# A change to a kernel

A Trainium2 kernel in Tile. Each change is traced through the code before it is run; then its result is given, and at the end why.

## The inputs

From the reference program:

~~~python
D_MODEL = 1024
BATCH = 1
SEQ = 512
DEPTH = 1
N_META = 16
HG_HEADS = 4
HG_HEAD_DIM = 128
D_HG = HG_HEADS * HG_HEAD_DIM
HG_CHUNK = 64
D_LRU = D_MODEL
LRU_BLOCKS = 8
LRU_BLOCK = D_LRU // LRU_BLOCKS
CONV_WIDTH = 4
LRU_C = 8.0
N_GROUPS = 4
EXPERTS_PER_GROUP = 8
N_EXPERTS = N_GROUPS * EXPERTS_PER_GROUP
TOP_K = 2
D_EXPERT = 512
MOE_BLOCK = 512
EPS = 1e-6
SPLIT_SIZES = (D_HG, D_HG, D_HG, D_HG, D_LRU, D_LRU, D_MODEL, D_MODEL)
D_IN = sum(SPLIT_SIZES)
kernel_name = "hybrid_hgrn2_rglru_hmoe_block"
_drawn_inputs = setup_inputs
def setup_inputs(seed: int = 0) -> dict:
    key = jax.random.key(seed)
    ks = jax.random.split(key, 26)
    f32 = jnp.float32
    nrm = lambda k, shape, scale: jax.random.normal(k, shape, f32) * scale
    u = jax.random.uniform(ks[13], (DEPTH, D_LRU), f32, minval=0.9, maxval=0.999)
    a0 = u ** (1.0 / LRU_C)
    return {
        "x": nrm(ks[0], (BATCH, SEQ, D_MODEL), 1.0),
        "meta_tokens": nrm(ks[1], (N_META, D_MODEL), 1.0),
        "norm1_g": 1.0 + nrm(ks[2], (DEPTH, D_MODEL), 0.02),
        "w_in": nrm(ks[3], (DEPTH, D_MODEL, D_IN), D_MODEL ** -0.5),
        "hg_lower_bounds": nrm(ks[4], (DEPTH + 1, D_HG), 0.1),
        "hg_norm_g": 1.0 + nrm(ks[5], (DEPTH, D_HG), 0.02),
        "conv_w": nrm(ks[6], (DEPTH, CONV_WIDTH, D_LRU), CONV_WIDTH ** -0.5),
        "conv_b": nrm(ks[7], (DEPTH, D_LRU), 0.01),
        "lru_w_r": nrm(ks[8], (DEPTH, LRU_BLOCKS, LRU_BLOCK, LRU_BLOCK), LRU_BLOCK ** -0.5),
        "lru_b_r": nrm(ks[9], (DEPTH, D_LRU), 0.01),
        "lru_w_i": nrm(ks[10], (DEPTH, LRU_BLOCKS, LRU_BLOCK, LRU_BLOCK), LRU_BLOCK ** -0.5),
        "lru_b_i": nrm(ks[11], (DEPTH, D_LRU), 0.01),
        "lru_lambda": jnp.log(a0) - jnp.log1p(-a0),
        "w_up_a": nrm(ks[14], (DEPTH, D_HG, D_MODEL), D_HG ** -0.5),
        "w_up_b": nrm(ks[15], (DEPTH, D_LRU, D_MODEL), D_LRU ** -0.5),
        "w_out": nrm(ks[16], (DEPTH, D_MODEL, D_MODEL), D_MODEL ** -0.5),
        "norm2_g": 1.0 + nrm(ks[17], (DEPTH, D_MODEL), 0.02),
        "w_group": nrm(ks[18], (DEPTH, D_MODEL, N_GROUPS), D_MODEL ** -0.5),
        "b_group": nrm(ks[19], (DEPTH, N_GROUPS), 0.01),
        "w_router": nrm(ks[20], (DEPTH, N_GROUPS, D_MODEL, EXPERTS_PER_GROUP), D_MODEL ** -0.5),
        "b_router": nrm(ks[21], (DEPTH, N_GROUPS, EXPERTS_PER_GROUP), 0.01),
        "w_gate": nrm(ks[22], (DEPTH, N_EXPERTS, D_MODEL, D_EXPERT), D_MODEL ** -0.5),
        "w_up": nrm(ks[23], (DEPTH, N_EXPERTS, D_MODEL, D_EXPERT), D_MODEL ** -0.5),
        "w_down": nrm(ks[24], (DEPTH, N_EXPERTS, D_EXPERT, D_MODEL), D_EXPERT ** -0.5),
        "final_g": 1.0 + nrm(ks[25], (D_MODEL,), 0.02),
    }
def setup_inputs(seed=0):
    import zlib
    import numpy as np
    out = dict(_drawn_inputs(seed))
    spreads = {}
    factors = {'hg_norm_g': 3.196,
     'lru_b_r': 64.0,
     'lru_b_i': 56.368,
     'b_group': 10.487,
     'b_router': 11.679,
     'final_g': 7.865,
     'norm2_g': 3.02}
    for name, (base, spread) in spreads.items():
        noise = np.random.default_rng([zlib.crc32(name.encode()), seed]).standard_normal(out[name].shape)
        drawn = base * np.exp(spread * noise) if base else spread * noise
        out[name] = __import__('jax').numpy.asarray(drawn.astype(out[name].dtype))
    for name, factor in factors.items():
        out[name] = (out[name] * factor).astype(out[name].dtype)
    return out
~~~

## The kernel

This version passes the check below. Parts that the changes do not touch are left out, as marked.

~~~python
import math
from contextlib import ExitStack
import concourse.bass as bass
import concourse.tile as tile
from concourse import mybir
from concourse._compat import with_exitstack
F32 = mybir.dt.float32
F32R = mybir.dt.float32r
BF16 = mybir.dt.bfloat16
I32 = mybir.dt.int32
U8 = mybir.dt.uint8
U32 = mybir.dt.uint32
AF = mybir.ActivationFunctionType
OP = mybir.AluOpType
AX = mybir.AxisListType
T = 512
M = 16
N = T + M
D = 1024
KD = D // 128
H = 4
NB = 8
NE = 32
FE = 512
CAP = 64
EPS = 1e-6
BIG = 3.0e38
PARTS = ((0, 256), (256, 528))
PARTS4 = ((0, 256), (252, 528))
NLATE = 9
EV1, EV2 = 2, 5
LEVELS = (64, 32, 16, 8, 4, 2, 1)
@with_exitstack
def hybrid_block_kernel(ctx: ExitStack, tc: tile.TileContext, x, meta, norm1_g, w_in, hg_lb,
                        hg_norm_g, conv_w, conv_b, w_r, b_r, w_i, b_i, lam, w_up_a, w_up_b,
                        w_out, norm2_g, w_group, b_group, w_router, b_router, w_gate, w_up,
                        w_down, final_g, out):
    nc = tc.nc
    PE, ACT, DVE, POOL, SP = nc.tensor, nc.scalar, nc.vector, nc.gpsimd, nc.sync
    x2, out2 = x[0], out[0]
    w_in2, wua, wub, wout2 = w_in[0], w_up_a[0], w_up_b[0], w_out[0]
    const = ctx.enter_context(tc.tile_pool(name="const", bufs=1))
    psum = ctx.enter_context(tc.tile_pool(name="psum", bufs=8, space=bass.MemoryType.PSUM))
    big = ctx.enter_context(tc.tile_pool(name="big", bufs=1))
    misc = ctx.enter_context(tc.tile_pool(name="misc", bufs=1, side="right"))
    dram = ctx.enter_context(tc.tile_pool(name="dram", bufs=1, space=bass.MemoryType.DRAM))
    free = []
    pool_of = {}
    seq = [0]
    def add_slots(pool, names):
        for n in names:
            pool_of[n] = pool
            free.append(n)
    def uniq(name):
        seq[0] += 1
        return f"{name}_{seq[0]}"
    def slot(shape, dtype, name):
        s = free.pop(0)
        return pool_of[s].tile(shape, dtype, name=uniq(name), tag=s), s
    def give(*ss):
        free.extend(ss)
    def ms(tag, shape, dtype, name):
        return misc.tile(shape, dtype, name=uniq(name), tag="m" + tag)
    def ps(shape, name, dtype=F32):
        return psum.tile(shape, dtype, name=name, tag="ps")
    def bc_row(ap1d, n):
        return bass.AP(tensor=ap1d.tensor, offset=ap1d.offset, ap=[[0, 128], [1, n]])
    def split(hi, lo, src, he, le):
        if he is ACT:
            ACT.activation(hi, src, AF.Copy)
        else:
            he.tensor_copy(hi, src)
        le.tensor_sub(lo, src, hi.bitcast(F32))
    ident = const.tile([128, 128], F32, name="ident")
    tri = const.tile([128, 128], BF16, name="tri")
    mhalf = const.tile([128, 4], F32, name="mhalf")
    DVE.memset(mhalf, -0.5)
    epsc = const.tile([128, 1], F32, name="epsc")
    DVE.memset(epsc, EPS)
    warm = const.tile([128, 1], F32, name="warm")
    ACT.activation(warm, epsc, AF.Square)
    def rms_scale(dst, ss, n):
        ACT.activation(dst, ss, AF.Identity, scale=1.0 / n, bias=epsc[:dst.shape[0]])
        POOL.tensor_tensor(dst, dst, mhalf[:dst.shape[0], :dst.shape[1]], op=OP.pow)
    add_slots(big, [f"s{i}" for i in range(13)])
    raw_slots = [free.pop(0) for _ in range(2)]
    hl_slots = [free.pop(0) for _ in range(3)]
    cnt = {"raw": 0, "hl": 0}
    def raw_tile(shape, src):
        s = raw_slots[cnt["raw"] % 2]
        cnt["raw"] += 1
        t_ = big.tile(shape, F32, name=uniq("raw"), tag=s)
        srcs = src if isinstance(src, list) else [src]
        n = shape[1] // len(srcs)
        for i, a in enumerate(srcs):
            SP.dma_start(t_[:, n * i:n * i + n], a)
        return t_
    def hl_tile(shape, src, he, le):
        s = hl_slots[cnt["hl"] % 3]
        cnt["hl"] += 1
        t_ = big.tile([shape[0], 2] + list(shape[1:]), F32R, name=f"hl{cnt['hl']}", tag=s)
        split(t_[:, 0], t_[:, 1], src, he, le)
        return t_[:, 0], t_[:, 1]
    class Weights:
        def __init__(self):
            self.seq, self.raw, self.ready = [], [], []
            self.ri = 0
        def columns(self, src, c0, he, le):
            K = src.shape[0]
            self.seq.append((src[:, c0:c0 + 256].rearrange("(k p) c -> p k c", p=128),
                             [128, K // 128, 256], [slice(0, 128), slice(128, 256)], he, le))
        def rows(self, src, r0, he, le):
            n = src.shape[1]
            self.seq.append((src[r0:r0 + 256].rearrange("(k p) c -> p k c", p=128),
                             [128, 2, n], [slice(0, n // 2), slice(n // 2, n)], he, le))
        def blocks(self, srcs, b0, he, le):
            self.seq.append(([src[b0:b0 + 2].rearrange("b i j -> i b j") for src in srcs],
                             [128, 2 * len(srcs), 128], [slice(0, 128)], he, le))
        def load(self):
            if self.ri < len(self.seq):
                src, shape, cuts, he, le = self.seq[self.ri]
                self.ri += 1
                t_ = raw_tile(shape, src)
                self.raw += [(t_[:, :, c], he, le) for c in cuts]
        def prep(self):
            if not self.raw:
                self.load()
            if self.raw:
                src, he, le = self.raw.pop(0)
                self.ready.append(hl_tile(list(src.shape), src, he, le))
            if len(self.raw) < 2:
                self.load()
        def next(self):
            while len(self.ready) < 1:
                self.prep()
            return self.ready.pop(0)
    W = Weights()
    for h in (0, 2):
        for base in (512, 1024, 0, 1536):
            W.columns(w_in2, base + 128 * h, ACT, POOL)
    for b in range(0, NB, 2):
        W.columns(w_in2, 2048 + 128 * b, ACT, POOL)
        W.columns(w_in2, 3072 + 128 * b, ACT, POOL)
        W.blocks([w_r[0], w_i[0]], b, ACT, POOL)
    for j in range(0, KD, 2):
        he = DVE if j else ACT
        W.columns(w_in2, 4096 + 128 * j, he, POOL)
        if 0 < j < KD - 2:
            W.rows(wout2, 128 * (j - 2), DVE, POOL)
        W.columns(wua, 128 * j, he, POOL)
        W.columns(w_in2, 5120 + 128 * j, he, POOL)
        W.columns(wub, 128 * j, he, POOL)
    for j in (KD - 4, KD - 2):
        W.rows(wout2, 128 * j, DVE, POOL)
    def dense(outs, cols_, nk, aH, aL, w_=None):
        wh, wl = w_ or W.next()
        for k in range(nk):
            if k == nk // 2 and len(W.ready) < 2:
                W.prep()
            for w, a in ((wh, aH), (wh, aL), (wl, aH)):
                for o, (c0, c1) in zip(outs, cols_):
                    PE.matmul(o[:, :c1 - c0], w[:, k, :], hsl(a, k, c0, c1),
                              start=(k == 0 and w is wh and a is aH),
                              stop=(k == nk - 1 and w is wl))
            yield
    def proj(all_tokens, use, parts=PARTS, w=None):
        if all_tokens:
            pp = [ps([128, b - a], "pj") for a, b in parts]
            yield from dense(pp, parts, KD, hnH, hnL)
            use(pp)
        else:
            p_ = ps([128, 512], "pj")
            yield from dense([p_], [(M, N)], KD, hnH, hnL, w)
            use(p_)
    def interleave(main, sides, every):
        sides = list(sides)
        n = 0
        for _ in main:
            n += 1
            if sides and n % every == 0:
                g_ = sides.pop(0)
                if next(g_, "end") != "end":
                    sides.append(g_)
        return sides
    def open_tmp(name):
        g_ = tc.tile_pool(name=name, bufs=1, side="right", reuse_waits="tile")
        return g_, g_.__enter__()
    tp, tmp = open_tmp("start")
    jp = tmp.tile([128, 128], I32, name="jp")
    POOL.iota(jp, pattern=[[1, 128]], base=0, channel_multiplier=-1)
    DVE.tensor_scalar(ident, jp, 0.0, None, op0=OP.is_equal)
    DVE.tensor_scalar(tri, jp, 0.0, None, op0=OP.is_gt)
    hnH, hnL, hn_s = [], [], []
    for i in range(2):
        a, s = slot([128, 4, N], F32R, "hnH")
        b, s2 = slot([128, 4, N], F32R, "hnL")
        hnH.append(a)
        hnL.append(b)
        hn_s += [s, s2]
    def hsl(lst, k, a, b):
        return lst[k // 4][:, k % 4, a:b]
    g1row = tmp.tile([1, D], F32, name="g1row")
    ACT.dma_start(g1row, norm1_g)
    ones1 = tmp.tile([1, 128], F32, name="ones1")
    DVE.memset(ones1, 1.0)
    rows = tmp.tile([84, 128], F32, name="rows")
    xt = []
    for i in range(5):
        t_ = tmp.tile([128, D], F32, name="xt", bufs=5)
        xt.append(t_)
        if i == 0:
            SP.dma_start(t_[:M], meta)
            SP.dma_start(t_[M:], x2[:128 - M])
        else:
            SP.dma_start(t_[:min(128, N - 128 * i)], x2[128 * i - M:min(128 * i - M + 128, N - M)])
        if i == 1:
            W.load()
    g1p = [ps([128, 512], "g1p") for _ in range(2)]
    for q in range(2):
        PE.matmul(g1p[q], ones1, g1row[:, 512 * q:512 * q + 512], start=True, stop=True)
    R = {}
    r0 = 0
    for nm, src, n in (("hgg", hg_norm_g[0], 4), ("lb0", hg_lb[0], 4), ("lb1", hg_lb[1], 4),
                       ("cw", conv_w[0].rearrange("a b -> (a b)"), 32), ("cb", conv_b[0], 8),
                       ("br", b_r[0], 8), ("bi", b_i[0], 8), ("lam", lam[0], 8)):
        SP.dma_start(rows[r0:r0 + n], src.rearrange("(a b) -> a b", b=128))
        R[nm] = (r0, r0 + n)
        r0 += n
    rs1, hn1 = [], []
    def stats1(i):
        n = min(128, N - 128 * i)
        ss = tmp.tile([128, 1], F32, name="ss1", bufs=5)
        sq = tmp.tile([128, D], F32, name="sq", bufs=1)
        ACT.activation(sq[:n], xt[i][:n], AF.Square, accum_out=ss[:n])
        rs = tmp.tile([128, 1], F32, name="rs1", bufs=5)
        rms_scale(rs[:n], ss[:n], D)
        rs1.append(rs)
    def norm1(i):
        n = min(128, N - 128 * i)
        hn = tmp.tile([128, D], F32, name="hn", bufs=3)
        for q in range(2):
            DVE.scalar_tensor_tensor(hn[:n, 512 * q:512 * q + 512], xt[i][:n, 512 * q:512 * q + 512], rs1[i][:n],
                                     g1p[q][:n], op0=OP.mult, op1=OP.mult)
        hn1.append(hn)
    def columns1(i):
        n = min(128, N - 128 * i)
        c0 = 128 * i
        for q in range(2):
            p = ps([128, 4, 128], "pT")
            for k in range(4):
                PE.transpose(p[:, k, :n], hn1[i][:n, (4 * q + k) * 128:(4 * q + k + 1) * 128], ident[:n, :n])
            ACT.activation(hnH[q][:, :, c0:c0 + n], p[:, :, :n], AF.Copy)
            DVE.tensor_sub(hnL[q][:, :, c0:c0 + n], p[:, :, :n], hnH[q].bitcast(F32)[:, :, c0:c0 + n])
    pp, w2 = {}, []
    def first(j, i, passes=(0, 1, 2)):
        c0, c1 = PARTS[i]
        if (j, i) not in pp:
            pp[j, i] = ps([128, 272], "pj")
        for n in passes:
            w, a = ((0, hnH), (0, hnL), (1, hnH))[n]
            for k in range(KD):
                PE.matmul(pp[j, i][:, :c1 - c0], w2[j][w][:, k], hsl(a, k, c0, c1), start=(k == 0 and n == 0),
                          stop=(k == KD - 1 and n == 2))
    order = tc.manual_schedule(engines={PE.engine, DVE.engine, ACT.engine, POOL.engine})
    order.__enter__()
    stats1(0)
    stats1(1)
    norm1(0)
    norm1(1)
    w2.append(W.next())
    columns1(0)
    columns1(1)
    first(0, 0)
    stats1(2)
    norm1(2)
    stats1(3)
    columns1(2)
    w2.append(W.next())
    norm1(3)
    stats1(4)
    first(1, 0, (0, 1))
    norm1(4)
    columns1(3)
    columns1(4)
    W.prep()
    first(1, 0, (2,))
    first(0, 1)
    first(1, 1)
    order.__exit__(None, None, None)
    pp = [[pp[j, i] for i in range(2)] for j in range(2)]
    cols = const.tile([128, r0], F32, name="cols")
    p = ps([128, 512], "pc")
    PE.transpose(p[:, :r0], rows[:r0], ident[:r0, :r0])
    DVE.tensor_copy(cols, p[:, :r0])
    def col(nm, i=None):
        a, b = R[nm]
        return cols[:, a:b] if i is None else cols[:, a + i:a + i + 1]
    lbt = const.tile([128, 5, 4], F32, name="lbt")
    LB = lbt[:, 0]
    DVE.tensor_max(lbt[:, 2], col("lb0"), col("lb1"))
    DVE.tensor_sub(lbt[:, 3], col("lb0"), lbt[:, 2])
    DVE.tensor_sub(lbt[:, 4], col("lb1"), lbt[:, 2])
    ACT.activation(lbt[:, 3:5], lbt[:, 3:5], AF.Exp)
    DVE.tensor_add(lbt[:, 2], lbt[:, 3], lbt[:, 4])
    DVE.reciprocal(lbt[:, 2], lbt[:, 2])
    DVE.tensor_mul(LB, lbt[:, 3], lbt[:, 2])
    FA, FB, NFA = lbt[:, 1], lbt[:, 2], lbt[:, 3]
    DVE.tensor_scalar(FA, LB, -0.5, 0.5, op0=OP.mult, op1=OP.add)
    DVE.tensor_add(FB, LB, FA)
    DVE.tensor_scalar(NFA, FA, -1.0, None, op0=OP.mult)
    hb = const.tile([128, 16], F32, name="hb")
    DVE.tensor_scalar(hb, cols[:, R["br"][0]:R["bi"][1]], 0.5, None, op0=OP.mult)
    spt = const.tile([128, 6, 8], F32, name="spt")
    C4, NC4, y_, s_, s2_, a_ = (spt[:, i] for i in range(6))
    DVE.tensor_scalar(a_, col("lam"), -1.0, 0.0, op0=OP.mult, op1=OP.max)
    DVE.scalar_tensor_tensor(y_, col("lam"), -1.0, col("lam"), op0=OP.mult, op1=OP.min)
    ACT.activation(y_, y_, AF.Exp)
    DVE.tensor_scalar(s_, y_, 2.0, None, op0=OP.add)
    DVE.reciprocal(s_, s_)
    DVE.tensor_mul(s_, s_, y_)
    DVE.tensor_mul(s2_, s_, s_)
    DVE.tensor_scalar(y_, s2_, 1.0 / 17, 1.0 / 15, op0=OP.mult, op1=OP.add)
    for n in (13, 11, 9, 7, 5, 3, 1):
        DVE.tensor_mul(y_, y_, s2_)
        DVE.tensor_scalar(y_, y_, 1.0 / n, None, op0=OP.add)
    DVE.tensor_mul(y_, y_, s_)
    DVE.scalar_tensor_tensor(C4, y_, 2.0, a_, op0=OP.mult, op1=OP.add)
    DVE.tensor_scalar(C4, C4, 4.0, None, op0=OP.mult)
    DVE.tensor_scalar(NC4, C4, -1.0, None, op0=OP.mult)
    nln2 = const.tile([128, 2], F32, name="nln2")
    DVE.memset(nln2[:, 1:], 2.0 ** -60)
    DVE.memset(nln2[:, :1], -math.log(2.0))
    nln2, tiny = nln2[:, :1], nln2[:, 1:]
    tp.__exit__(None, None, None)
    tp, tmp = open_tmp("hgrn")
    def tw(name, shape=(128, N), dtype=F32):
        return tmp.tile(list(shape), dtype, name=uniq(name), tag="tw", bufs=7)
    rmask = tmp.tile([128, N], F32, name="rmask")
    POOL.memset(rmask, 1.0)
    for c in range(4):
        POOL.memset(rmask[:, M + 128 * c:M + 128 * c + 1], 0.0)
    ones64 = tw("ones64", [128, 64])
    POOL.memset(ones64, 1.0)
    lmask = tmp.tile([128, 7, 4, 64], U8, name="lmask")
    for li, m in enumerate(LEVELS):
        nb = 64 // m
        m1 = tw("m1", [128, 64])
        POOL.affine_select(out=m1, in_=ones64, pattern=[[-2 * m, nb], [0, m]],
                           compare_op=OP.is_ge, fill=0.0, base=0, channel_multiplier=1)
        POOL.affine_select(out=m1, in_=m1, pattern=[[2 * m, nb], [0, m]],
                           compare_op=OP.is_ge, fill=0.0, base=m - 1, channel_multiplier=-1)
        DVE.tensor_copy(lmask[:, li], m1[:, None, :].to_broadcast([128, 4, 64]))
    oaH, s = slot([128, 4, T], F32R, "oaH")
    oaL, s2 = slot([128, 4, T], F32R, "oaL")
    oa_s = [s, s2]
    G, Kk, SO, QT, VT = {}, {}, {}, {}, {}
    def use_f(h):
        def f(pp):
            sg = tw("sg")
            kk = tmp.tile([128, N], F32, name="kk", bufs=4)
            for (a, b), p_ in zip(PARTS, pp):
                ACT.activation(sg[:, a:b], p_[:, :b - a], AF.Tanh, scale=0.5)
            DVE.tensor_scalar(kk, sg, NFA[:, h:h + 1], FA[:, h:h + 1], op0=OP.mult, op1=OP.add)
            ACT.activation(sg, sg, AF.Ln, scale=FA[:, h:h + 1], bias=FB[:, h:h + 1])
            G[h] = tmp.tile([128, N], F32, name="g", bufs=4)
            DVE.tensor_tensor_scan(G[h], rmask, sg, 0.0, op0=OP.mult, op1=OP.add)
            Kk[h] = kk
        return f
    def use_q(h):
        def f(p_):
            QT[h] = tmp.tile([128, T], F32, name="qT", bufs=4)
            ACT.activation(QT[h], p_, AF.Copy)
        return f
    def use_v(h):
        def f(pp):
            VT[h] = tmp.tile([128, N], F32, name="vT", bufs=2)
            for (a, b), p_ in zip(PARTS, pp):
                DVE.tensor_copy(VT[h][:, a:b], p_[:, :b - a])
        return f
    def use_og(h):
        def f(p_):
            SO[h] = tmp.tile([128, T], F32, name="so", bufs=2)
            ACT.activation(SO[h], p_, AF.Tanh, scale=0.5)
            POOL.tensor_scalar(SO[h], SO[h], 1.0, 0.5, op0=OP.add, op1=OP.mult)
        return f
    def head_proj(h, kinds):
        for mk, al in kinds:
            for hh in (h, h + 1):
                yield from proj(al, mk(hh))
    FVQ = ((use_f, True), (use_v, True), (use_q, False))
    OG = ((use_og, False),)
    def hgrn_head(h):
        g = G[h]
        kk, qT, vT = Kk[h], QT[h], VT[h]
        gr = g[:, M:]
        E, Z = {}, {}
        def halves(ap, m):
            v_ = ap.rearrange("p (b u i) -> p b u i", u=2, i=m)
            return v_[:, :, 0, :], v_[:, :, 1, :]
        def decay(li):
            if li >= len(LEVELS):
                return
            m = LEVELS[li]
            e = E[li] = tw("e", [128, T])
            eL, eU = halves(e, m)
            if m > 1:
                gL, gU = halves(gr, m)
                ref = gL[:, :, m - 1:m].to_broadcast([128, T // (2 * m), m])
                DVE.tensor_sub(eL, ref, gL)
                DVE.tensor_sub(eU, gU, ref)
                ACT.activation(e, e, AF.Exp)
            else:
                gL, gU = halves(gr, m)
                DVE.tensor_sub(eU, gU, gL)
                ACT.activation(eU, eU, AF.Exp)
        def weigh(li):
            if li >= len(LEVELS):
                return
            m = LEVELS[li]
            z = Z[li] = tw("z", [128, T])
            zL, zU = halves(z, m)
            eL, eU = halves(E.pop(li), m)
            if m > 1:
                DVE.tensor_mul(zL, halves(kk[:, M:], m)[0], eL)
            else:
                DVE.tensor_copy(zL, halves(kk[:, M:], m)[0])
            DVE.tensor_mul(zU, halves(qT, m)[1], eU)
        decay(0)
        kh = tw("kh")
        for c in range(4):
            a, b = (0, M) if c == 0 else (M + 128 * (c - 1), M + 128 * c)
            ACT.activation(kh[:, a:b], g[:, a:b], AF.Exp, scale=-1.0, bias=g[:, b - 1:b])
        weigh(0)
        decay(1)
        v = tmp.tile([128, 5, 128], F32, name="v", bufs=2)
        pv = ps([128, 4, 128], "pv")
        for c in range(4):
            PE.transpose(pv[:, c], vT[:, M + 128 * c:M + 128 * (c + 1)], ident)
        DVE.tensor_mul(kh[:, :M + 384], kh[:, :M + 384], kk[:, :M + 384])
        DVE.tensor_copy(v[:, 1:5], pv)
        yield
        sc = tmp.tile([128, 4, 128], F32, name="sc", bufs=2)
        pd = ps([128, 4, 128], "pd")
        for c in range(4):
            PE.matmul(pd[:, c], kk[:, M + 128 * c:M + 128 * (c + 1)], qT[:, 128 * c:128 * (c + 1)],
                      start=True, stop=True)
        DVE.tensor_tensor(sc, pd, ident[:, None, :].to_broadcast([128, 4, 128]), op=OP.mult)
        weigh(1)
        decay(2)
        qg = tmp.tile([128, T], F32, name="qg", bufs=2)
        ACT.activation(qg, gr, AF.Exp)
        ge = tmp.tile([128, 4], F32, name="gend", bufs=2)
        DVE.tensor_copy(ge, qg.rearrange("p (c t) -> p c t", t=128)[:, :, 127])
        yield
        pk = ps([128, 4, 128], "pk")
        PE.transpose(pk[:M, 0], kh[:, :M], ident)
        for c in range(1, 4):
            PE.transpose(pk[:, c], kh[:, M + 128 * (c - 1):M + 128 * c], ident)
        kt = tmp.tile([128, 4, 128], F32, name="kt", bufs=2)
        ACT.activation(kt[:M, 0], pk[:M, 0], AF.Copy)
        ACT.activation(kt[:, 1:4], pk[:, 1:4], AF.Copy)
        pm = ps([128, 128], "pm")
        PE.transpose(pm[:M], vT[:, :M], ident)
        ACT.activation(v[:M, 0], pm[:M], AF.Copy)
        DVE.tensor_mul(qg, qT, qg)
        yield
        S = []
        pl = None
        for li, m in enumerate(LEVELS):
            if li % 2 == 0:
                pl = ps([128, 2, 4, 64], "pl")
            z = Z.pop(li)
            for c in range(4):
                zc = z[:, 128 * c:128 * (c + 1)]
                PE.matmul(pl[:, li % 2, c], zc, halves(zc, m)[1], start=True, stop=True)
            if li < 4:
                pS = ps([128, 128], "pS")
                n = M if li == 0 else 128
                PE.matmul(pS, kt[:n, li], v[:n, li], start=True, stop=True)
                st = tmp.tile([128, 128], F32, name="st", bufs=8)
                if li == 0:
                    DVE.tensor_copy(st, pS)
                else:
                    DVE.scalar_tensor_tensor(st, S[-1], ge[:, li - 1:li], pS,
                                             op0=OP.mult, op1=OP.add)
# ... lines 486 to 496 left out
        ss = tmp.tile([128, 4], F32, name="ss2", bufs=2)
        sq = tmp.tile([128, 128], F32, name="sq2", bufs=2)
        for c in range(4):
            ACT.activation(sq, po[:, c], AF.Square, accum_out=ss[:, c:c + 1])
        rs = tmp.tile([128, 4], F32, name="rs2", bufs=2)
        rms_scale(rs, ss, 128)
        on = tw("on", [128, 4, 128])
        DVE.tensor_tensor(on, po, rs[:, :, None].to_broadcast([128, 4, 128]), op=OP.mult)
        yield
        yield
# ... lines 507 to 510 left out
        DVE.scalar_tensor_tensor(o32, pt.rearrange("p c t -> p (c t)"), col("hgg", h), SO[h],
                                 op0=OP.mult, op1=OP.mult)
        split(oaH[:, h], oaL[:, h], o32, ACT, POOL)
        yield
    def chain(*gs):
        for g_ in gs:
            yield from g_
# ... lines 518 to 525 left out
    def add_ob():
        for lst, nm in ((obH, "obH"), (obL, "obL")):
            t_, s = slot([128, 4, T], F32R, nm)
            lst.append(t_)
            ob_s.append(s)
    add_ob()
    sides = [hgrn_head(2), hgrn_head(3)]
    def end_heads():
        for g_ in sides:
            run(g_)
        sides.clear()
        tp.__exit__(None, None, None)
        late = ctx.enter_context(tc.tile_pool(name="late", bufs=1, side="right", reuse_waits="tile"))
        add_slots(late, [f"t{i}" for i in range(NLATE)])
    def lru():
# ... lines 541 to 543 left out
        gp = tc.tile_pool(name="gelu", bufs=1, reuse_waits="tile")
        pool_of["g"] = gp.__enter__()
        for b0 in range(0, NB, 2):
            bs = (b0, b0 + 1)
            XC = ms("AH"[b0 // 2 % 2], [128, 2, N], F32, "xc")
            RR = ms("C", [128, 2, N], F32, "r")
            TH = ms("D", [128, 2, N], F32, "th")
            GE = (ms("E", [128, 2, T], F32, "ge") if b0 % 4 else
                  pool_of["g"].tile([128, 2, T], F32, name=uniq("ge"), tag="g"))
            XH = {}
            WG = []
# ... lines 555 to 569 left out
            def gates(b):
                xh, i = XH[b], b - b0
                r, th = RR[:, i], TH[:, i]
                for gi, dst in enumerate((r, iv)):
                    pg = [ps([128, 272], "pg") for _ in PARTS]
                    for w, a in ((0, 0), (0, 1), (1, 0)):
                        for (c0, c1), p_ in zip(PARTS, pg):
                            PE.matmul(p_[:, :c1 - c0], WG[w][:, 2 * gi + i], xh[:, a, c0:c1], start=(w == 0 and a == 0), stop=(w == 1))
                    for (c0, c1), p_ in zip(PARTS, pg):
                        ACT.activation(dst[:, c0:c1], p_[:, :c1 - c0], AF.Tanh, scale=0.5, bias=hb[:, 8 * gi + b:8 * gi + b + 1])
                ACT.activation(th, r, AF.Tanh, scale=C4[:, b:b + 1], bias=C4[:, b:b + 1])
                DVE.scalar_tensor_tensor(XC[:, i], iv, 1.0, XC[:, i], op0=OP.add, op1=OP.mult)
            def use_ly(b):
                def f(p_):
                    c, ge = math.sqrt(2 / math.pi), GE[:, b - b0]
                    ACT.activation(ge, p_, AF.Square, scale=math.sqrt(0.044715 * c))
                    DVE.scalar_tensor_tensor(ge, ge, c, p_, op0=OP.add, op1=OP.mult)
                    ACT.activation(ge, ge, AF.Tanh)
                    DVE.scalar_tensor_tensor(ge, ge, 1.0, p_, op0=OP.add, op1=OP.mult)
                return f
# ... lines 590 to 595 left out
            yield from proj(False, use_ly(b0))
            w_ly = W.next()
            WG += W.next()
            gates(b0)
            yield
# ... lines 601 to 604 left out
            def finish(b0=b0, bs=bs, XC=XC, RR=RR, TH=TH, GE=GE):
# ... lines 606 to 609 left out
                if b0 == 4:
                    end_heads()
                    add_ob()
                for i, b in enumerate(bs):
                    av, u, ge = RR[:, i], TH[:, i], GE[:, i]
                    ACT.activation(av, av, AF.Exp, scale=NC4[:, b:b + 1], bias=NC4[:, b:b + 1])
# ... lines 616 to 623 left out
        late2 = ctx.enter_context(tc.tile_pool(name="late2", bufs=1, reuse_waits="tile"))
        add_slots(late2, ["u0"])
    n = 0
    for _ in chain(head_proj(2, OG), lru()):
        n += 1
        if sides and n % EV2 == 0:
            g_ = sides.pop(0)
            if next(g_, "end") != "end":
                sides.append(g_)
    h32 = []
    for i in range(2):
        t_, s = slot([128, 2, D], F32, "h")
        h32.append(t_)
        SP.dma_start(t_, x2[256 * i:256 * (i + 1)].rearrange("(t p) d -> p t d", p=128))
    def tk(lst, t, a=0, b=D):
        return lst[t // 2][:, t % 2, a:b]
    mg_s = [free.pop(0) for _ in range(2)]
    EW = [(w[0].rearrange("e (p k) c -> p e k c", p=128), nk) for w, nk in ((w_gate, 8), (w_up, 8), (w_down, 4))]
    last_p = NE // 2 - 1
    CUTS = [[(e, e + 1, k, k + 4, 0, 512) for k in (0, 4) for e in (0, 1)]] * 2 + \
        [[(e, e + 1, k, k + 2, 0, 1024) for k in (0, 2) for e in (0, 1)]]
    pieces, pieces0 = [], []
    for p_ in range(last_p + 1):
        for m in range(3):
            cuts = CUTS[m]
            if p_ == 0 and m == 0:
                cuts = cuts[:2]
                pieces0 = [(0, 0, 0, 2, k, k + 1, 0, 512) for k in range(4, 8)]
            if p_ == last_p and m == 2:
                cuts = [(0, 2, k, k + 1, c, c + 512) for c in (0, 512) for k in range(4)]
            pieces += [(m, p_) + c for c in cuts]
    at = {}
    nxt = [0]
    def note(tab, t_, s, cut):
        e0, e1, k0, k1, c0, c1 = cut
        for e in range(e0, e1):
            for k in range(k0, k1):
                for c in range(c0, c1, 512):
                    tab[e, k, c] = (t_[:, e - e0, k - k0, c - c0:c - c0 + 512], s)
    def fetch(t_, s, piece):
        m, p, e0, e1, k0, k1, c0, c1 = piece
        SP.dma_start(t_, EW[m][0][:, 2 * p + e0:2 * p + e1, k0:k1, c0:c1])
        note(at.setdefault((m, p), {}), t_, s, piece[2:])
    def prefetch(n=len(pieces)):
        while n and nxt[0] < len(pieces) and free:
            n -= 1
            piece = pieces[nxt[0]]
            nxt[0] += 1
            e0, e1, k0, k1, c0, c1 = piece[2:]
            t_, s = slot([128, e1 - e0, k1 - k0, c1 - c0], F32, "wx")
            fetch(t_, s, piece)
    def weight(tab, e, k, c0):
        return tab[e, k, c0][0]
    def take(m, p):
        tab = at.pop((m, p))
        return tab, sorted({s for _, s in tab.values() if s})
    def gate(dst):
        got = []
        run(proj(False, got.append))
        ACT.activation(dst, got[0], AF.Sigmoid)
    def up(nk, aH, aL):
        p_ = ps([128, 512], "pj")
        run(dense([p_], [(0, T)], nk, aH, aL))
        return p_
    def out_proj(mg):
        for half in range(2):
            wh, wl = W.next()
            W.prep()
            for t in range(4):
                p_ = ps([128, 512], "po2")
                for k in range(2):
                    for a, w in ((0, wh), (0, wl), (1, wh)):
                        PE.matmul(p_, mg[:, a, k, 128 * t:128 * t + 128], w[:, k, :],
                                  start=(k == 0 and a == 0 and w is wh), stop=(k == 1 and a == 1))
                hs = tk(h32, t, 512 * half, 512 * half + 512)
                DVE.tensor_add(hs, hs, p_)
    def merge():
        prev = None
        for jj in range(KD // 2):
# ... lines 703 to 716 left out
            if jj == KD // 2 - 1:
                give(*hn_s)
                prefetch()
            else:
                prefetch(1)
            for i in range(2):
                DVE.tensor_mul(gB[:, i], gB[:, i], up(KD, obH, obL))
                DVE.tensor_add(gA[:, i], gA[:, i], gB[:, i])
                split(mg[:, 0, i], mg[:, 1, i], gA[:, i], ACT, POOL)
            prev, before = mg, prev
        return before, prev
    def big_or_late(s, shape, dtype, name):
        return pool_of[s].tile(shape, dtype, name=uniq(name), tag=s)
    mg2, mg = merge()
    g2k = const.tile([128, 8], F32, name="g2k")
    SP.dma_start(g2k, norm2_g[0].rearrange("(p k) -> p k", k=8))
    gf8 = const.tile([8, 128], F32, name="gf8")
# ... lines 734 to 740 left out
    brow = const.tile([128, 40], F32, name="brow")
# ... lines 742 to 749 left out
    iota1 = const.tile([128, CAP], F32, name="iota1")
    POOL.iota(iota1, pattern=[[1, CAP]], base=1, channel_multiplier=0, allow_small_or_imprecise_dtypes=True)
    iotau = const.tile([128, NE], U32, name="iotau")
    POOL.iota(iotau, pattern=[[1, NE]], base=0, channel_multiplier=0)
    onesb = const.tile([128, 128], BF16, name="onesb")
    DVE.memset(onesb, 1.0)
    rt = ms("D", [128, 1020], F32, "rt")
    nrt = [0]
    def rtile(shape):
        n = math.prod(shape)
        nrt[0] += n
        names = "abcd"[:len(shape)]
        return rt[:, nrt[0] - n:nrt[0]].rearrange(f"p ({' '.join(names)}) -> p {' '.join(names)}",
                                                  **dict(zip(names, shape)))
    LG = rtile([4, 40])
    SEL = const.tile([128, 4, NE], BF16, name="SEL")
    TAB = const.tile([128, 4, NE // 2, 12], BF16, name="TAB")
    RS = const.tile([128, 2, 4], F32, name="RS")
    def tt(n, nm, dtype=F32):
        return const.tile([128] + (n if isinstance(n, list) else [n]), dtype, name=nm, bufs=1)
    HD = dram.tile([T, D], F32, name="HD")
    def norm2(t):
        ACT.dma_start(HD[128 * t:128 * t + 128], tk(h32, t))
        sq = ms("E", [128, D], F32, "sqh")
        ACT.activation(sq, tk(h32, t), AF.Square, accum_out=RS[:, 0, t:t + 1])
        rms_scale(RS[:, 1, t:t + 1], RS[:, 0, t:t + 1], D)
    def transposed(t):
        hT = ms("ACFG"[t], [128, 8, 128], F32, "hT")
        hv = tk(h32, t).rearrange("p (j k) -> p k j", k=8)
        for q in range(2):
            p_ = ps([128, 4, 128], "pT")
            for k in range(4):
                PE.transpose(p_[:, k], hv[:, 4 * q + k, :], ident)
            ACT.activation(hT[:, 4 * q:4 * q + 4], p_, AF.Copy)
        return hT
    TV = [[rtile([4, 8]), rtile([4, 8]).bitcast(U32)] for _ in range(2)]
    og, ml, O12 = rtile([4, 4]), rtile([4, 4, 8]), rtile([4, 2, NE])
    def top(vals, t, lvl):
        v, i_ = (a[:, t] for a in TV[lvl])
        DVE.max(v, vals)
        DVE.max_index(i_, v, vals)
        return i_
    lgT, two = rtile([2, 128]), rtile([40])
    DVE.tensor_add(two, ident[:, :40], ident[:, 64:104])
    def logits(t, hT):
        pl = ps([128, 512], "plg")
        for k in range(8):
            u = 64 * (k % 2)
            PE.matmul(pl[u:u + 64, :128], wr[:, k], hT[:, k], start=(k < 2), stop=(k >= 6))
        DVE.tensor_copy(lgT[:, t % 2], pl[:, :128])
        return pl
    def choose(t, pl):
        PE.matmul(pl[:, 128:168], lgT[:, t % 2], two, start=True, stop=True)
        DVE.scalar_tensor_tensor(LG[:, t], pl[:, 128:168], RS[:, 1, t:t + 1], brow, op0=OP.mult, op1=OP.add)
        gi = top(LG[:, t, 0:8], t, 0)
        DVE.tensor_tensor(og[:, t], iotau[:, :4], gi[:, 0:1].to_broadcast([128, 4]), op=OP.not_equal)
        DVE.scalar_tensor_tensor(ml[:, t], og[:, t][:, :, None].to_broadcast([128, 4, 8]), -BIG,
                                 LG[:, t, 8:].rearrange("p (g e) -> p g e", g=4), op0=OP.mult, op1=OP.add)
        ei = top(ml[:, t].rearrange("p g e -> p (g e)"), t, 1)
        DVE.tensor_tensor(O12[:, t], iotau[:, None, :].to_broadcast([128, 2, NE]),
                          ei[:, 0:2][:, :, None].to_broadcast([128, 2, NE]), op=OP.is_equal)
        DVE.tensor_add(SEL[:, t], O12[:, t, 0], O12[:, t, 1])
    def ranks(t, pr):
        for i in range(t + 1):
            PE.matmul(pr[:, t], tri if i == t else onesb, SEL[:, i], start=(i == 0), stop=(i == t))
        DVE.scalar_tensor_tensor(RK[:, t], pr[:, t], 1.0, SEL[:, t], op0=OP.add, op1=OP.mult)
    def weights():
        (gv, _), (ev, _) = TV
        ex, w = rtile([4, 6]), rtile([3, 4])
        tabf = lgT.rearrange("p a b -> p (a b)")
        tb = tabf.rearrange("p (t a c) -> p t a c", t=4, c=4)
        POOL.iota(tb[:, :, :, 3], pattern=[[128, 4], [0, NE // 2]], base=-2 * T, channel_multiplier=1,
                  allow_small_or_imprecise_dtypes=True)
        DVE.tensor_tensor(ex[:, :, :4], LG[:, :, 0:4], gv[:, :, 0:1].to_broadcast([128, 4, 4]), op=OP.subtract)
# ... lines 824 to 835 left out
        TV_ = TAB.rearrange("p t a (c i) -> p (t a) c i", i=3)
# ... lines 837 to 840 left out
    def onehots(oh, rk, ts=range(4)):
        for t in ts:
            DVE.tensor_tensor(oh[:, t].rearrange("p (e s) -> p e s", e=2),
                              iota1[:, None, :].to_broadcast([128, 2, CAP]),
                              rk[:, t][:, :, None].to_broadcast([128, 2, CAP]),
                              op=OP.is_equal)
    def by_slot(p, rows):
# ... lines 848 to 850 left out
        sw = const.tile([128, 4], F32, name="sw", bufs=3)
        DVE.tensor_reduce(sw, pw[:, :12].rearrange("p (c i) -> p c i", i=3), axis=AX.X, op=OP.add)
        DVE.tensor_scalar(sw[:, 3:4], sw[:, 3:4], 2.0 * T, None, op0=OP.add)
        if rows:
            idx = const.tile([128, 1], I32, name="idx", bufs=1)
            DVE.tensor_copy(idx, sw[:, 3:4])
            POOL.indirect_dma_start(XG, None, HD[:], bass.IndirectOffsetOnAxis(ap=idx, axis=0),
                                    bounds_check=T - 1, oob_is_err=False)
        DVE.tensor_copy(sw[CAP:, 0:1], sw[CAP:, 1:2])
        return sw
    def token_onehots(i, sw):
        oht = OHT[:, i]
        DVE.tensor_scalar(oht, iotat, sw[:, 3:4], None, op0=OP.is_equal)
        return oht
    def operand():
        xv = XG.rearrange("s (p k) -> s k p", k=8)
        for q in range(2):
            p_ = ps([128, 4, 128], "pxs")
            for k in range(4):
                PE.transpose(p_[:, k], xv[:, 4 * q + k], ident)
            gains(q, p_)
    def gains(q, p_):
        DVE.tensor_tensor(XS[:, 4 * q:4 * q + 4], p_,
                          g2k[:, 4 * q:4 * q + 4][:, :, None].to_broadcast([128, 4, 128]), op=OP.mult)
    def up_proj(w2, name):
        p_ = ps([128, FE], name)
        for k in range(8):
            for e in range(2):
                PE.matmul(p_[CAP * e:CAP * e + CAP], XS[:, k, CAP * e:CAP * e + CAP],
                          weight(w2, e, k, 0), start=(k == 0), stop=(k == 7))
        return p_
    def glu(pg, pu, sw):
        ACT.activation(HG, pg, AF.Silu, scale=sw[:, 2:3])
        DVE.scalar_tensor_tensor(HG, pu, sw[:, 2:3], HG, op0=OP.mult, op1=OP.mult)
    def hidden_T():
        pt = ps([128, 4, 128], "pht")
        hv = HG.rearrange("s (p k) -> s k p", k=4)
        for k in range(4):
            PE.transpose(pt[:, k], hv[:, k], ident)
        ACT.activation(HT, pt.rearrange("p f s -> p (f s)"), AF.Copy)
    def down_steps(p_, w2, half, ks):
        for k in ks:
            for e in range(2):
                PE.matmul(p_[CAP * e:CAP * e + CAP], HT[:, 128 * k + CAP * e:128 * k + CAP * e + CAP],
                          weight(w2, e, k, 512 * half), start=(k == 0), stop=(k == 3))
    def down_proj(w2, half, sw):
        p_ = ps([128, 512], "py")
        down_steps(p_, w2, half, range(4))
        yh = Y[half][:, 0]
        ACT.activation(yh, p_, AF.Copy, scale=sw[:, 0:1])
        DVE.scalar_tensor_tensor(Y[half][:, 1], p_, sw[:, 0:1], yh.bitcast(F32), op0=OP.mult, op1=OP.subtract)
    def combine(oht, half):
        for t in range(4):
            p_ = ps([128, 512], "pcb")
            for i in range(2):
                PE.matmul(p_, oht[:, 128 * t:128 * t + 128], Y[half][:, i],
                          start=(i == 0), stop=(i == 1))
            hs = tk(h32, t, 512 * half, 512 * half + 512)
            DVE.tensor_add(hs, hs, p_)
    def ahead(p):
        onehots(OH, RK[:, :, 2 * p:2 * p + 2])
        return by_slot(p, True)
# ... lines 913 to 916 left out
    prefetch()
    wo = [W.next() for _ in range(2)]
    order = tc.manual_schedule(engines={PE.engine, DVE.engine})
    order.__enter__()
    hts, pls = [], []
    OHI = ms("B", [128, 1024], F32, "OHI")
    OH = OHI[:, :256].bitcast(BF16).rearrange("p (t s) -> p t s", t=4)
    iotat = OHI[:, 256:768]
    RK = OHI[:, 768:896].rearrange("p (t e) -> p t e", t=4)
    POOL.iota(iotat, pattern=[[1, T]], base=0, channel_multiplier=0, allow_small_or_imprecise_dtypes=True)
    def last(t, half):
        p_ = ps([128, 512], "po2")
        wh, wl = wo[half]
        for k in range(2):
            for a, w in ((0, wh), (0, wl), (1, wh)):
                PE.matmul(p_, mg[:, a, k, 128 * t:128 * t + 128], w[:, k, :],
                          start=(k == 0 and a == 0 and w is wh), stop=(k == 1 and a == 1))
        hs = tk(h32, t, 512 * half, 512 * half + 512)
        DVE.tensor_add(hs, hs, p_)
    def early(t):
        norm2(t)
        hts.append(transposed(t))
    def slots0(t):
        ranks(t, pr)
        onehots(OH0, RK[:, :, 0:2], [t])
    def dispatch(t, half):
        PE.matmul(px[half], OH0[:, t], tk(h32, t, 512 * half, 512 * half + 512), start=(t == 0), stop=(t == 3))
# ... lines 944 to 979 left out
    XG = ms("A", [128, D], F32, "XG")
    ACT.activation(XG[:, :512], px[0], AF.Copy)
    DVE.tensor_copy(XG[:, 512:], px[1])
    XS = ms("C", [128, 8, 128], F32, "XS")
# ... lines 984 to 989 left out
    def feed(m, p, f):
        tab, ss = take(m, p)
        r = f(tab)
        if (m, p) == (2, last_p - 2):
            gfb_s.append(ss.pop())
        give(*ss)
        prefetch()
        return r
    for p in range(last_p + 1):
        if 0 < p < last_p:
            onehots(OH, RK[:, :, 2 * p + 2:2 * p + 4])
        pg = feed(0, p, lambda w2: up_proj(w2, "pgt"))
        if p == 0:
            OHT = ms("D", [128, 2, 512], F32R, "OHT")
            Y = [ms(c, [128, 2, 512], F32R, "Y") for c in "EF"]
            HG_ = ms("G", [128, 2, 512], F32, "HG")
            HG, HT = HG_[:, 0], HG_[:, 1]
# ... lines 1007 to 1020 left out
        if p == last_p:
            for half in range(2):
                combine(back, half)
        pu = feed(1, p, lambda w2: up_proj(w2, "put"))
        glu(pg, pu, sw)
        if 0 < p < last_p:
# ... lines 1027 to 1029 left out
        if p < last_p:
            operand()
            feed(2, p, lambda w2: [down_proj(w2, half, sw) for half in range(2)])
        back = oht
        if p == 0:
            rm = const.tile([128, 1], F32, name="rm")
# ... lines 1036 to 1038 left out
            rr = const.tile([1, 8], F32, name="rr")
# ... lines 1040 to 1042 left out
            rounds = const.tile([1, 1], I32, name="rounds")
# ... lines 1044 to 1048 left out
    SS = tt([3, 4], "ssf")
    down_proj(wd, 0, sw)
    py = ps([128, 512], "py")
    down_steps(py, wd, 1, range(2))
    combine(back, 0)
    for t in range(4):
        ACT.activation(sq, tk(h32, t, 0, 512), AF.Square, accum_out=SS[:, 0, t:t + 1])
        ACT.activation(SS[:, 0, t:t + 1], SS[:, 0, t:t + 1], AF.Identity, scale=1.0 / D, bias=epsc)
        POOL.tensor_tensor(u0[:, t], tk(h32, t, 0, 512), gfb[:, :512], op=OP.mult)
    down_steps(py, wd, 1, range(2, 4))
    y1, oh1 = HG, back.bitcast(F32)
    DVE.tensor_scalar(y1, py, sw[:, 0:1], None, op0=OP.mult)
    for t in range(4):
# ... lines 1062 to 1064 left out
        ACT.activation(sq, hs, AF.Square, accum_out=SS[:, 1, t:t + 1])
        rs = SS[:, 2, t:t + 1]
        ACT.activation(rs, SS[:, 1, t:t + 1], AF.Identity, scale=1.0 / D, bias=SS[:, 0, t:t + 1])
        POOL.tensor_tensor(rs, rs, mhalf[:, :1], op=OP.pow)
    for t in range(4):
        o, hs, rs = outs[t][0], tk(h32, t, 512), SS[:, 2, t:t + 1]
        if t < 3:
            ACT.activation(o[:, :512], u0[:, t], AF.Copy, scale=rs)
        DVE.scalar_tensor_tensor(o[:, 512:], hs, rs, gfb[:, 512:], op0=OP.mult, op1=OP.mult)
        if t == 3:
            DVE.tensor_scalar(o[:, :512], u0[:, t], rs, None, op0=OP.mult)
        SP.dma_start(out2[128 * t:128 * t + 128], o)
    give(*ss_, s, s2, *gfb_s, *[s for _, s in outs])
    order.__exit__(None, None, None)
    nr = nc.values_load(rounds[0:1, 0:1], min_val=0, max_val=T // CAP - 1)
    with tc.If(nr > 0):
        XG = ms("A", [128, D], F32, "XG")
        POOL.memset(XG, 0.0)
        DVE.tensor_scalar(RK, RK, float(-CAP), None, op0=OP.add)
        with tc.For_i(0, nr):
            with tc.For_i(0, NE // 4) as i4:
                for i in range(2):
# ... lines 1087 to 1089 left out
                    tabs, ss = [], []
                    for (w, nk), cuts in zip(EW, CUTS):
                        tabs.append({})
                        for cut in cuts:
                            e0, e1, k0, k1, _, c1 = cut
                            t_, s = slot([128, e1 - e0, k1 - k0, c1], F32, "wx")
                            SP.dma_start(t_, w[:, bass.ds(i4 * 4 + 2 * i + e0, e1 - e0), k0:k1, :])
                            ss.append(s)
                            note(tabs[-1], t_, s, cut)
                    glu(up_proj(tabs[0], "pgt"), up_proj(tabs[1], "put"), sw)
                    hidden_T()
# ... lines 1101 to 1114 left out
        for t in range(4):
            sq, s = slot([128, D], F32, "sqf")
            o, s2 = slot([128, D], F32, "o")
            ACT.activation(sq, tk(h32, t), AF.Square, accum_out=SS[:, 0, t:t + 1])
            rs = SS[:, 2, t:t + 1]
            rms_scale(rs, SS[:, 0, t:t + 1], D)
            DVE.scalar_tensor_tensor(o, tk(h32, t), rs, gfb, op0=OP.mult, op1=OP.mult)
            SP.dma_start(out2[128 * t:128 * t + 128], o)
            give(s, s2)
_INS = ['x', 'meta_tokens', 'norm1_g', 'w_in', 'hg_lower_bounds', 'hg_norm_g', 'conv_w', 'conv_b',
        'lru_w_r', 'lru_b_r', 'lru_w_i', 'lru_b_i', 'lru_lambda', 'w_up_a', 'w_up_b', 'w_out',
        'norm2_g', 'w_group', 'b_group', 'w_router', 'b_router', 'w_gate', 'w_up', 'w_down', 'final_g']
_OUTS = [((1, 512, 1024), 'float32')]
def kernel(**inputs):
# ... lines 1129 to 1135 left out
    for name in _INS:
        a = _np.ascontiguousarray(inputs[name])
        arrays[f"in_{name}_dram"] = a
        args.append(nc.dram_tensor(f"in_{name}_dram", a.shape, _mybir.dt.from_np(a.dtype), kind="ExternalInput").ap())
    for i, (shape, dtype) in enumerate(_OUTS):
        dt = _mybir.dt.from_np(_np.dtype(dtype))
        args.append(nc.dram_tensor(f"out_{i}_dram", shape, dt, kind="ExternalOutput").ap())
# ... lines 1143 to 1148 left out
~~~

## The check

Each version is built for the chip and then run in the instruction-level simulator with its race detector on. The run must end, and the outputs must be finite and agree with the reference within bounds. A version can fail by a data race, a semaphore race, a deadlock, NaN or inf, wrong values, a read of memory that it has not written, or a refusal by the build. The simulator fills memory that was never written with NaN and refuses most reads of bytes that still belong to an earlier tile. Tile gives a tile its slot at its first write; tiles of one tag take their slots in the order in which the code first writes them, while other ready work may be reordered; a deadlock over slots is found when the kernel is built.

## Change 1, to the kernel above

~~~diff
--- before.py
+++ after.py
@@ -121,7 +121,7 @@
                 src, shape, cuts, he, le = self.seq[self.ri]
                 self.ri += 1
                 t_ = raw_tile(shape, src)
-                self.raw += [(t_[:, :, c], he, le) for c in cuts]
+                self.raw += [(t_[:, :, c], he[i] if isinstance(he, tuple) else he, le) for i, c in enumerate(cuts)]
         def prep(self):
             if not self.raw:
                 self.load()
@@ -137,7 +137,7 @@
     W = Weights()
     for h in (0, 2):
         for base in (512, 1024, 0, 1536):
-            W.columns(w_in2, base + 128 * h, ACT, POOL)
+            W.columns(w_in2, base + 128 * h, (POOL, ACT) if (h, base) == (0, 512) else ACT, POOL)
     for b in range(0, NB, 2):
         W.columns(w_in2, 2048 + 128 * b, ACT, POOL)
         W.columns(w_in2, 3072 + 128 * b, ACT, POOL)
@@ -204,16 +204,15 @@
     ones1 = tmp.tile([1, 128], F32, name="ones1")
     DVE.memset(ones1, 1.0)
     rows = tmp.tile([84, 128], F32, name="rows")
-    xt = []
-    for i in range(5):
-        t_ = tmp.tile([128, D], F32, name="xt", bufs=5)
-        xt.append(t_)
+    xt = [tmp.tile([128, D], F32, name="xt", bufs=5) for _ in range(5)]
+    for i in (0, 1, 4, 2, 3):
+        t_ = xt[i]
         if i == 0:
             SP.dma_start(t_[:M], meta)
             SP.dma_start(t_[M:], x2[:128 - M])
         else:
             SP.dma_start(t_[:min(128, N - 128 * i)], x2[128 * i - M:min(128 * i - M + 128, N - M)])
-        if i == 1:
+        if i == 4:
             W.load()
     g1p = [ps([128, 512], "g1p") for _ in range(2)]
     for q in range(2):
@@ -265,6 +264,7 @@
     order.__enter__()
     stats1(0)
     stats1(1)
+    stats1(4)
     norm1(0)
     norm1(1)
     w2.append(W.next())
@@ -274,10 +274,9 @@
     stats1(2)
     norm1(2)
     stats1(3)
+    w2.append(W.next())
     columns1(2)
-    w2.append(W.next())
     norm1(3)
-    stats1(4)
     first(1, 0, (0, 1))
     norm1(4)
     columns1(3)
~~~

### Trace

1. Hunks in order.
   - `load`: the piece's `he` may now be a tuple indexed by cut. Touches the `self.raw` tuples only.
   - `W` list: the first entry, (h, base) = (0, 512), gets `(POOL, ACT)`. Touches the hi half of the first hl tile.
   - `xt`: five tiles created up front, loaded in order 0, 1, 4, 2, 3. `W.load()` moves behind tile 4. Touches tag `xt` and the SP queue.
   - Schedule: `stats1(4)` moves to third place, before `norm1(0)`. Touches tags `ss1`, `rs1`, `sq` and the Python list `rs1`.
   - Schedule: the second `w2.append(W.next())` moves ahead of `columns1(2)`, and the old `stats1(4)` call goes. Touches hl slots and `self.raw`.

2. Does the tuple reach `split` as one engine? `W.columns` stores `he` in `self.seq`. `load` unpacks it, `cuts` has two slices, and `he[i]` gives POOL for columns 0..127 and ACT for 128..255. `prep` pops `src, he, le`, so `hl_tile` gets a single engine. All other entries are not tuples and take `else he`. Closed by the `isinstance` expression.

3. Is POOL legal for the hi half? In `split`, `he.tensor_copy(hi, src)` becomes a GpSimd copy from the F32 raw tile in SBUF to the F32R hl tile in SBUF. No PSUM is touched, and the Trainium skill's GPSIMD page lists `tensor_copy` among its operations. Then `le.tensor_sub(lo, src, hi.bitcast(F32))` runs on POOL too, reading what POOL just wrote. The partitions are the same, so each core reads its own 16, and Tile records the dependency on `hi`. Nothing left open here.

4. Loads. Tag `xt` has `bufs=5` and five tiles. First writes come as 0, 1, 4, 2, 3, each into a free slot. Tile 4: `min(128, 528-512)` = 16 rows, source `x2[496:512]`, 16 rows. Tile 2: `x2[240:368]`. Tile 3: `x2[368:496]`. Each tile still receives its own tokens, because `t_ = xt[i]` is indexed by i. The list `xt` stays in order 0..4 since it was built by the comprehension. Closed.

5. Weight stream. `W.load()` at i = 4 gives raw = [a, b] in raw slot 0.
   - First `W.next()`: `ready` is empty, `prep` pops a into hl slot 0, raw has one entry, so `load` adds c, d in raw slot 1.
   - Second `W.next()`: pops b into hl slot 1, raw = [c, d], length 2, no load.
   - `W.prep()` pops c into hl slot 2, then loads the third piece into raw slot 0, whose readers a and b were traced earlier.
   The moved `W.next()` sees the same counts, and `first(1, 0, ...)` still finds `w2[1]`. Can manual ordering close a cycle? POOL has pow for 0, 1 and 4, then the copy and subtraction of a; those wait on SP loads and ACT sums already ahead. No edge goes back to later work.

6. Does `stats1(4)` in third place keep its own buffers straight? `sq` has one buffer and `n` = 16, so it writes `sq[:16]`; ACT order puts it behind `stats1(1)`. `ss` and `rs` each have five buffers for five calls. `rms_scale(rs[:16], ss[:16], D)` writes partitions 0..15 of its `rs`. Storage holds.

7. How do consumers find these tiles? `stats1` ends with `rs1.append(rs)`, which is positional. `norm1(i)` reads `rs1[i][:n]`, indexed by block number. By hand:
   - `stats1(0)`: rs1 = [r0].
   - `stats1(1)`: [r0, r1].
   - `stats1(4)`: [r0, r1, r4].
   - `norm1(0)` reads r0, `norm1(1)` reads r1: right.
   - `stats1(2)`: [r0, r1, r4, r2].
   - `norm1(2)` reads `rs1[2]` = r4, with n = `min(128, 528-256)` = 128.
   Here r4 was written only on partitions 0..15. The instruction `DVE.scalar_tensor_tensor(hn[:n, ...], xt[i][:n, ...], rs1[i][:n], g1p[q][:n], ...)` takes a [128, 1] pointer scalar, one value per partition, so it reads partitions 16..127 of r4.

8. Does anything write those 112 values? The name `rs1` is tagged in `tmp` pool "start", the first pool opened on the right beside `misc`. Before this point no `ms(...)` call is printed, and each of the five `rs1` calls has its own buffer, so no earlier tile lay there. `rms_scale` restricts both the ACT and the POOL instruction to `rs[:n]`; no memset covers `rs`. The bytes were never written, so they hold the NaN fill. A DVE instruction reads them, on every schedule, since the choice of list entry is made in Python.

9. Is the other list safe? `hn1.append(hn)` follows the `norm1` calls 0, 1, 2, 3, 4, so `columns1(i)` finds its own tile. `hn` has `bufs=3`: `norm1(3)` needs the slot of hn 0, whose readers in `columns1(0)` are earlier; `norm1(4)` takes hn 1's. No deadlock there.

10. Later consequences. `norm1(3)` reads `rs1[3]` = r2, a fully written tile of another block's scales. `norm1(4)` reads `rs1[4]` = r3, rows 0..15. Both give finite but wrong normalisation. The scalar misread in `norm1(2)` would also turn hn rows 16..127 into NaN, and through `PE.transpose` spoil whole columns of `hnH`.

11. Weighing. The engine choice, DMA order and weight stream trace clean. The misindexed `rs1` list is certain. Its first effect is the read of unwritten partitions 16..127 of r4 in `norm1(2)`; NaN spread comes from that read and wrong values in blocks 3 and 4 come later. The expected failure is therefore the read of never-written memory, with NaN on the way as the alternative label for the same event.

Verdict before the run: it reads memory that it has not written, or goes out of bounds (chance of passing: 2 in 100).

### Result

The version read memory that it had not written, or went out of bounds.

~~~text
RuntimeError: Attempt to read data for sbuf tensor rs1_135 (id: 33) accessed memory that's partially uninitialized
~~~

## Trying a fix

Step 7 found this fault: the message's `rs1_135` is most likely r4, "partially uninitialized" because only its 16 rows are written. Scales must be found by block number, so `rs1` becomes a dictionary keyed by `i`, which keeps the early `stats1(4)`; `hn1` still appends in block order.

~~~diff
--- before.py
+++ after.py
@@ -226,5 +226,5 @@
         R[nm] = (r0, r0 + n)
         r0 += n
-    rs1, hn1 = [], []
+    rs1, hn1 = {}, []
     def stats1(i):
         n = min(128, N - 128 * i)
@@ -234,5 +234,5 @@
         rs = tmp.tile([128, 1], F32, name="rs1", bufs=5)
         rms_scale(rs[:n], ss[:n], D)
-        rs1.append(rs)
+        rs1[i] = rs
     def norm1(i):
         n = min(128, N - 128 * i)
~~~

Each `norm1(i)` now reads the scale that `stats1(i)` wrote, over the same `n` rows, and every key exists before its read. No tile, slot or instruction is added. What remains is what the first fault may have hidden: the POOL copy into an F32R tile, whose rounding must match what the matmuls expect, and the fixed order of the engines. The traced order shows no cycle, so a pass is likely. Chance of passing: 90 in 100.

The patched version passed the check.

The run confirms that keying `rs1` by block number removes the unwritten read, and that the outputs agree with the reference; the patched version was not run on a chip. The patch cures the fault, adds no ordering and gives up no part of the change. The Pool copy, the load order and the two moved calls passed together, and no run tested them singly. `hn1` is also positional, but `norm1` still runs 0 to 4, so no other printed place needs mending.

## Why change 1 failed

A tile looked up by position in a list is the right one only while the appends run in block order. The rule against unwritten reads comes from the check and the message. Before the change, `stats1` was called in ascending order, 0 to 4, so position equalled block number.

A chip would be harmed (not run): by the code, block 2 would be scaled by block 4's values and leftover bytes, block 3 by block 2's, block 4 by block 3's.

The trace in hindsight. The forecast before the run was right. Step 7 decided it by running the appends by hand, and step 8 closed the way out by checking that no memset and no wider write covers the other 112 partitions. The failing run stopped at the read, so it did not show the wrong scales of step 10; the patched version has none of them, since `rs1[i] = rs` cures them too. Its pass supports steps 3 to 6 in the simulator: the Pool copy, the load order, the earlier `W.next()` and the moved `stats1(4)` remain in it.

To carry over. When a change reorders calls that append to a Python list, check every reader that indexes the list by block number; rerun the appends by hand and compare the rows each tile had written with the rows read.
